# A change to a kernel

A Trainium2 kernel in Tile. Each change is traced through the code before it is run; then its result is given, and at the end why.

## The inputs

From the reference program:

~~~python
D_MODEL = 1024
BATCH = 1
SEQ = 512
DEPTH = 1
HEAD_DIM = 64
N_HEADS_MOBA = 8
N_HEADS_SB = 8
WIDTH_MOBA = N_HEADS_MOBA * HEAD_DIM
WIDTH_SB = N_HEADS_SB * HEAD_DIM
MOBA_BLOCK = 256
MOBA_TOPK = 3
MOBA_Q_CHUNK = 16
SB_Q_BLOCK = 128
REL_BUCKETS = 32
REL_MAX_DIST = 128
NORM_EPS = 1e-6
NEG_INF = -1e30
PROJ_SPLITS = [WIDTH_MOBA] * 4 + [WIDTH_SB] * 4 + [D_MODEL] * 2
IN_WIDTH = sum(PROJ_SPLITS)
SPLIT_POINTS = [int(c) for c in np.cumsum(PROJ_SPLITS)[:-1]]
kernel_name = "hybrid_moba_stickbreaking_block"
_drawn_inputs = setup_inputs
def setup_inputs(seed: int = 0) -> dict:
    key = jax.random.key(seed)
    ks = jax.random.split(key, 10)
    f32 = jnp.float32
    x = jax.random.normal(ks[0], (BATCH, SEQ, D_MODEL), f32)
    norm_w = 1.0 + 0.02 * jax.random.normal(ks[1], (DEPTH, D_MODEL), f32)
    w_in = jax.random.normal(ks[2], (DEPTH, D_MODEL, IN_WIDTH), f32) * D_MODEL ** -0.5
    merge_gate_b = 0.01 * jax.random.normal(ks[3], (DEPTH, 2 * D_MODEL), f32)
    q_norm_w = 1.0 + 0.02 * jax.random.normal(ks[4], (DEPTH, HEAD_DIM), f32)
    k_norm_w = 1.0 + 0.02 * jax.random.normal(ks[5], (DEPTH, HEAD_DIM), f32)
    rel_bias = 0.2 * jax.random.normal(ks[6], (N_HEADS_MOBA, REL_BUCKETS), f32)
    w_up_moba = jax.random.normal(ks[7], (DEPTH, WIDTH_MOBA, D_MODEL), f32) * WIDTH_MOBA ** -0.5
    w_up_sb = jax.random.normal(ks[8], (DEPTH, WIDTH_SB, D_MODEL), f32) * WIDTH_SB ** -0.5
    w_out = jax.random.normal(ks[9], (DEPTH, D_MODEL, D_MODEL), f32) * D_MODEL ** -0.5
    return {"x": x, "norm_w": norm_w, "w_in": w_in, "merge_gate_b": merge_gate_b,
            "q_norm_w": q_norm_w, "k_norm_w": k_norm_w, "rel_bias": rel_bias,
            "w_up_moba": w_up_moba, "w_up_sb": w_up_sb, "w_out": w_out}
def setup_inputs(seed=0):
    import zlib
    import numpy as np
    out = dict(_drawn_inputs(seed))
    spreads = {}
    factors = {'norm_w': 7.659,
     'merge_gate_b': 42.633,
     'q_norm_w': 8.0,
     'k_norm_w': 8.0,
     'rel_bias': 6.823}
    for name, (base, spread) in spreads.items():
        noise = np.random.default_rng([zlib.crc32(name.encode()), seed]).standard_normal(out[name].shape)
        drawn = base * np.exp(spread * noise) if base else spread * noise
        out[name] = __import__('jax').numpy.asarray(drawn.astype(out[name].dtype))
    for name, factor in factors.items():
        out[name] = (out[name] * factor).astype(out[name].dtype)
    return out
~~~

## The kernel

This version passes the check below.

~~~python
from contextlib import ExitStack, nullcontext
import numpy as np
import concourse.bass as bass
import concourse.tile as tile
from concourse import mybir
from concourse._compat import with_exitstack
F32 = mybir.dt.float32
F32R = mybir.dt.float32r
BF16 = mybir.dt.bfloat16
AF = mybir.ActivationFunctionType
ALU = mybir.AluOpType
AX = mybir.AxisListType
P = 128
S = 512
HS = S // 2
D = 1024
KT = D // P
NT = S // P
H = 8
HD = 64
BUCKETS = 32
MAX_DIST = 128
EPS = 1e-6
BIG = 1e30
TW = S + P
SM = 32
WARM = 9
AT = {3: 6, 2: 3, 1: 0, 0: 2}
PQ = 10 * 32
TERMS = {"T1": ("11", "12"), "T2": ("22", "T1"), "T3": ("22", "12"), "T4": ("21", "T2")}
BLOCKS = [b + h for b in ("11", "21", "12", "22") for h in "ab"]
OUT = [b + h for b in ("11", "21", "T2", "T1", "T3", "22", "T4") for h in "ab"]
SUMS = {(4, 1): ("T1a",), (5, 1): ("T1b",), (6, 1): ("T2a",)}
Y_SUMS = {0: ("T2b",), 2: ("T3a", "T3b"), 5: ("T4a", "T4b")}
FRONT = ("g:0", "g:1", "g:2", "g:3", "g:4", "g:5", "g:6")
FILLS = ("q:0", "k:0", "za:0", "",
         "za:1", "q:1", "g:7", "",
         "k:1", "za:2", "g:8", "",
         "q:2", "za:3", "g:9", "",
         "k:2", "q:3", "zb:0", "g:10",
         "zb:1", "k:3", "up:0", "g:11",
         "zb:2", "g:12", "up:1", "g:13",
         "zb:3", "g:14", "up:2", "up:3",
         "g:15")
@with_exitstack
def hybrid_layer(ctx: ExitStack, tc: tile.TileContext, x, xT, w, rel, out):
    nc = tc.nc
    V, A, G, T = nc.vector, nc.scalar, nc.gpsimd, nc.tensor
    PSUM = bass.MemoryType.PSUM
    cp = ctx.enter_context(tc.tile_pool(name="cp", bufs=1))
    wp = ctx.enter_context(tc.tile_pool(name="wp", bufs=3))
    xp = ctx.enter_context(tc.tile_pool(name="xp", bufs=8))
    vp = ctx.enter_context(tc.tile_pool(name="vp", bufs=8))
    gp = ctx.enter_context(tc.tile_pool(name="gp", bufs=30))
    tp = ctx.enter_context(tc.tile_pool(name="tp", bufs=4))
    dp = ctx.enter_context(tc.tile_pool(name="dp", bufs=1, space=bass.MemoryType.DRAM))
    pp = ctx.enter_context(tc.tile_pool(name="pp", bufs=2, space=PSUM))
    BANKS = {"pj": 2, "s": 6}
    def bank(tag, name):
        return pp.tile([P, S], F32, tag=tag, bufs=BANKS[tag], name=name)
    def slot(name, dt=F32):
        return gp.tile([P, S], dt, tag="g", name=name)
    x0 = cp.tile([P, SM + S], F32, name="x0")
    raw0 = wp.tile([P, 1024], F32, tag="wr", bufs=3, name="wr0")
    nc.sync.dma_start(x0[:, :SM + P], xT[:, :SM + P])
    nc.scalar.dma_start(raw0[:, :S], w[0][:, :S])
    warm = tp.tile([P, P], BF16, tag="sx", bufs=2, name="warm")
    V.memset(warm, 0.0)
    half = cp.tile([P, NT], F32, name="half")
    G.memset(half, -0.5)
    spare = cp.tile([P, NT], F32, name="spare")
    A.activation(spare, half, AF.Copy)
    e_dr = dp.tile([H, TW], F32, name="e_dr")
    rb = cp.tile([H, BUCKETS], F32, name="rb")
    sm = x0[:, :SM]
    nw, mb, qw, kw = sm[:, 0:8], sm[:, 8:24], sm[:, 24:25], sm[:, 25:26]
    ahead, low, sums = [], {}, {}
    turn_of = cp.tile([1, 1], F32, name="turn_of")
    WO = w.shape[0] - len(BLOCKS)
    WV, VOUT = 8, [("v", b + h) for b in ("11", "22", "T2", "21", "T3", "T1", "T4") for h in "ab"]
    stream = list(range(WV)) + list(range(16, 16 + len(FRONT))) + VOUT + list(range(16 + len(FRONT), WO)) + OUT
    def block(name, base):
        return w[base + BLOCKS.index(name)]
    def load_v(name, part, after):
        t = vp.tile([P, H // 2, 2, P], F32, tag="v", name=f"v{name}{part}").rearrange("p a b d -> p (a b d)")
        sums["v", name + part] = t
        with tc.issue_after(after):
            return nc.gpsimd.dma_start(t, block(TERMS[name][0] + part, WV)).ins
    def add_v(name, part, after):
        if name == "T4":
            sums["v", "T4" + part] = sums["v", "T2" + part]
        two = TERMS[name][1] if name != "T4" else "21"
        src = sums["v", two + part] if two[0] == "T" else block(two + part, WV)
        with tc.issue_after(after):
            return nc.gpsimd.dma_start(sums["v", name + part], src, accum_op=ALU.add).ins
    def each(step, names, after):
        for name in names:
            for half in "ab":
                after = step(name, half, after)
        return after
    def sum_w(names, done):
        with tc.issue_after(G.tensor_copy(turn_of, done[:1, :1].bitcast(F32)).ins):
            for n in range(2):
                for name in names:
                    if n == 0:
                        sums[name] = vp.tile([P, H // 2, 2, P], F32, tag="v", name=name).rearrange("p a b d -> p (a b d)")
                    blk = TERMS[name[:2]][n]
                    src = sums[blk + name[2]] if blk[0] == "T" else w[WO + BLOCKS.index(blk + name[2])]
                    nc.gpsimd.dma_start(sums[name], src, **({"accum_op": ALU.add} if n else {}))
    count = [0]
    def load_w():
        while len(ahead) < 3 and count[0] < len(stream):
            ahead.append(fetch_w(count[0]))
            count[0] += 1
        return ahead.pop(0)
    def fetch_w(c):
        cuts = ((0, 512), (512, 1024)) if c < 2 else ((0, 1024),)
        item = stream[c]
        if item in sums:
            raw = sums[item]
        else:
            src = w[item] if isinstance(item, int) else block(item[1], WV) if item[0] == "v" else block(item, WO)
            raw = wp.tile([P, 1024], F32, tag="wr", bufs=3, name=f"wr{c}") if c else raw0
            for a, b in cuts:
                if a == 0 and 0 < c < 4:
                    raw_x(2 * c)
                if a or c:
                    nc.sync.dma_start(raw[:, a:b], src[:, a:b])
                if a == 0 and c < 4:
                    for k in (0, 1) if c == 0 else (2 * c + 1,):
                        raw_x(k)
        hi = wp.tile([P, 1024], F32R, tag="wh", name=f"wh{c}")
        lo = wp.tile([P, 1024], F32R, tag="wl", name=f"wl{c}")
        if c == 0:
            low[c] = load_x(0)
        for a, b in cuts:
            A.activation(hi[:, a:b], raw[:, a:b], AF.Copy)
            with tc.issue_after(low[0]) if c == 0 else nullcontext():
                low[c] = V.tensor_tensor(lo[:, a:b], raw[:, a:b], hi[:, a:b].bitcast(F32), op=ALU.subtract).ins
        return hi, lo
    xH, xL = [], []
    xraw = {}
    def raw_x(k):
        if k == 0:
            xraw[k] = x0[:, SM:]
            nc.sync.dma_start(x0[:, SM + P:], xT[:, SM + P:SM + S])
        else:
            xraw[k] = slot(f"xr{k}")
            nc.sync.dma_start(xraw[k], xT[:, SM + k * S:SM + (k + 1) * S])
        if k == 4:
            nc.sync.dma_start(rb, rel)
    def load_x(k):
        raw = xraw[k]
        h = xp.tile([P, S], F32R, tag="xh", name=f"xh{k}")
        l = xp.tile([P, S], F32R, tag="xl", name=f"xl{k}")
        if k == 0:
            for cs in (slice(0, P), slice(P, S)):
                V.tensor_scalar(h[:, cs], raw[:, cs], nw[:, k:k + 1], None, op0=ALU.mult)
        else:
            A.activation(h, raw, AF.Copy, scale=nw[:, k:k + 1])
        last = V.scalar_tensor_tensor(l, raw, nw[:, k:k + 1], h.bitcast(F32), op0=ALU.mult, op1=ALU.subtract)
        xH.append(h)
        xL.append(l)
        return last.ins
    pw = bank("pj", "pwarm")
    for i in range(WARM):
        T.matmul(pw.rearrange("p (i t) -> p i t", t=P), warm, warm.unsqueeze(1).to_broadcast([P, NT, P]),
                 start=True, stop=True)
    GROUPS = (("s", "s", "s", "s"), ("s", "s", "pj", "pj"))
    end, guard = [None], [None]
    def mm3(ps, aH, aL, bH, bL, start, stop, on=False):
        with tc.issue_after(guard[0]) if guard[0] and start else nullcontext():
            T.matmul(ps, aH, bL, start=start, stop=False, skip_group_check=on)
        T.matmul(ps, aL, bH, start=False, stop=False, skip_group_check=on)
        end[0] = T.matmul(ps, aH, bH, start=False, stop=stop, skip_group_check=on).ins
    def section_tc(group, name, first=False, hooks=None):
        ps = [bank(GROUPS[group][t], f"{name}{t}") for t in range(NT)]
        for c in range(4):
            hi, lo = load_w()
            if first:
                for k in (2 * c, 2 * c + 1)[c == 0:]:
                    load_x(k)
            if first and c == 0:
                opening(ps, hi, lo)
            for kk, t in steps(c) if not first or c else ():
                k = 2 * c + kk
                cs = slice(kk * S, (kk + 1) * S)
                ts = slice(t * P, (t + 1) * P)
                mm3(ps[t], xH[k][:, ts], xL[k][:, ts], hi[:, cs], lo[:, cs], k == 0, k == KT - 1)
            if hooks and c in hooks:
                hooks[c]()
        return ps
    def section_k(hooks):
        psr = bank("pj", "psR")
        ps = [bank(GROUPS[1][t], f"ka{t}") for t in range(NT)]
        w_of = [load_w()]
        for c in range(4):
            tiles = ((0, range(3)), (1, range(3)), (0, (3,)), (1, (3,))) if c == 0 else ((c, range(NT)),) if c > 1 else ()
            for n, (cc, ts_of) in enumerate(tiles):
                if cc == len(w_of):
                    w_of.append(load_w())
                hi, lo = w_of[cc]
                for at, (kk, t) in enumerate([(kk, t) for t in ts_of for kk in range(2)] if cc == 3 else
                                             [(kk, t) for kk in range(2) for t in ts_of]):
                    k = 2 * cc + kk
                    cs, ts = slice(kk * S, (kk + 1) * S), slice(t * P, (t + 1) * P)
                    mm3(ps[t], xH[k][:, ts], xL[k][:, ts], hi[:, cs], lo[:, cs], k == 0, k == KT - 1)
                    if c == 0 and n == 1 and at == 0:
                        spread_rows(psr)
            hooks[c]()
        return ps
    def opening(ps, hi, lo):
        for k in range(2):
            for n, (x, y) in enumerate(((xH, hi), (xL, hi), (xH, lo))):
                for t in range(NT):
                    T.matmul(ps[t], x[k][:, t * P:(t + 1) * P], y[:, k * S:(k + 1) * S],
                             start=(k == 0 and n == 0), stop=False)
    def steps(c, n=NT):
        if c == 3:
            return [(kk, i) for i in range(n) for kk in range(2)]
        return [(kk, i) for kk in range(2) for i in range(n)]
    last = {}
    ss = cp.tile([P, 2, NT], F32, name="ss")
    r = cp.tile([P, NT], F32, name="r")
    ms = cp.tile([P, NT], F32, name="ms")
    ones = cp.tile([P, P], F32R, name="ones")
    spare_ones = cp.tile([P, P], F32, name="spare_ones")
    G.memset(spare_ones, 1.0)
    A.activation(ones, spare_ones, AF.Copy)
    def row_norm():
        for t in range(NT):
            for m in range(2):
                xn = slot(f"xn{t}{m}")
                nc.sync.dma_start(xn, x[t * P:(t + 1) * P, m * S:(m + 1) * S])
                A.activation(xn, xn, AF.Square, accum_out=ss[:, m, t:t + 1])
        with tc.issue_after(last["table"]):
            G.tensor_tensor(ms, ss[:, 0, :], ss[:, 1, :], op=ALU.add)
        G.tensor_scalar(ms, ms, 1.0 / D, EPS, op0=ALU.mult, op1=ALU.add)
        G.tensor_tensor(r, ms, half, op=ALU.pow)
    begin = cp.tile([P, S + P + 1], F32, name="begin")
    G.memset(begin, 0.0)
    for cs, base in ((slice(0, S), S - P - 1), (slice(S, S + P + 1), 0)):
        G.affine_select(out=begin[:, cs], in_=begin[:, cs], pattern=[[-1, cs.stop - cs.start]],
                        compare_op=ALU.not_equal, fill=1.0, base=base, channel_multiplier=1)
    short = cp.tile([P, 3, P + 1], F32, name="om_short")
    for n, value in enumerate((1.0, 0.0, 1.0)):
        G.memset(short[:, n, P:], value)
    oms = [cp.tile([P, S + 1], F32, name=f"om{i}") for i in range(2)]
    for om in oms:
        G.memset(om[:, S:], 1.0)
    e_sb = cp.tile([H, TW], F32, name="e_sb")
    G.memset(e_sb, BIG)
    def bias_table():
        for b, m, n in _t5_runs():
            last["table"] = G.tensor_scalar(e_sb[:, m:m + n], rb[:, b:b + 1].to_broadcast([H, n]), -1.0, 1.0,
                                            op0=ALU.mult, op1=ALU.mult).ins
        nc.gpsimd.dma_start(e_dr, e_sb)
    ps_qa = section_tc(0, "qa", first=True, hooks={0: bias_table, 3: row_norm})
    loaded = each(load_v, ("T1", "T2"), G.tensor_scalar(ms, ms, HD * EPS, None, op0=ALU.mult).ins)
    R = cp.tile([P, S], F32, name="R")
    rr = [cp.tile([P, NT], dt, name=f"rr{n}") for n, dt in enumerate((F32R, F32))]
    A.activation(rr[0], r, AF.Copy)
    V.tensor_tensor(rr[1], r, rr[0].bitcast(F32), op=ALU.subtract)
    diag = [slot(f"diag{n}", F32R) for n in range(2)]
    eye = begin[:, S - P - 1:S - 1]
    V.tensor_tensor(diag[0].rearrange("p (t q) -> p t q", t=NT), eye.unsqueeze(1).to_broadcast([P, NT, P]),
                    rr[0].bitcast(F32).unsqueeze(2).to_broadcast([P, NT, P]), op=ALU.mult)
    for t in range(NT):
        A.activation(diag[1][:, t * P:(t + 1) * P], eye, AF.Copy, scale=rr[1][:, t:t + 1])
    def spread_rows(ps):
        T.matmul(ps, ones, diag[1], start=True, stop=False)
        T.matmul(ps, ones, diag[0], start=False, stop=True)
        A.activation(R, ps, AF.Copy)
    def normalize(k):
        raw = xraw[k]
        V.scalar_tensor_tensor(raw, raw, nw[:, k:k + 1], R, op0=ALU.mult, op1=ALU.mult)
        A.activation(xH[k], raw, AF.Copy)
        V.tensor_tensor(xL[k], raw, xH[k].bitcast(F32), op=ALU.subtract)
    mixed = {}
    def mix_x(k):
        a, b = xraw[k], xraw[k + 4]
        left, right = slice(0, HS), slice(HS, S)
        V.tensor_tensor(b[:, right], a[:, right], b[:, right], op=ALU.subtract)
        V.tensor_tensor(a[:, right], a[:, left], a[:, right], op=ALU.subtract)
        V.tensor_tensor(a[:, left], b[:, right], a[:, left], op=ALU.subtract)
        V.tensor_tensor(b[:, left], b[:, left], a[:, left], op=ALU.add)
        h = tp.tile([P, 4 * PQ], F32R, tag="pt", bufs=4, name=f"mx{k}")
        if k < 2:
            l = tp.tile([P, 4 * PQ], F32R, tag="turned", bufs=2, name=f"ml{k}")
            l = [l[:, n * S:(n + 1) * S] for n in range(2)]
        else:
            l = [tp.tile([P, S], F32R, tag=("p3", "sx")[n], bufs=2, name=f"ml{k}{n}") for n in range(2)]
        for n, raw in enumerate((a, b)):
            hi, lo = h[:, n * S:(n + 1) * S], l[n]
            A.activation(hi, raw, AF.Copy)
            V.tensor_tensor(lo, raw, hi.bitcast(F32), op=ALU.subtract)
            for cs, name in ((left, ("S2", "S4")[n]), (right, ("S3", "S1")[n])):
                mixed[name, k] = hi[:, cs], lo[:, cs]
    def load_bias(h):
        bt = oms[h % 2][:, :S]
        nc.sync.dma_start(bt, bass.AP(tensor=e_dr.tensor, offset=e_dr.offset + h * TW, ap=[[1, P], [1, S]]))
        return bt
    def blocks(a):
        return a.rearrange("p (i t) -> p i t", t=P)
    def mirror(a):
        return blocks(a)[:, :, ::-1]
    def head_norm(ps, name, after=None, behind=None):
        st = tp.tile([P, NT, H], F32, tag="st", bufs=2, name=f"{name}st")
        for t in range(NT):
            sq = tp.tile([P, S], F32, tag="sx", bufs=2, name=f"{name}sq{t}")
            A.activation(sq, ps[t], AF.Square)
            V.reduce_sum(st[:, t, :], sq.rearrange("p (h d) -> p h d", h=H), axis=AX.X)
            with tc.issue_after(after) if after else nullcontext():
                G.tensor_scalar(st[:, t, :], st[:, t, :], ms[:, t:t + 1], None, op0=ALU.add)
            last[name] = after = G.tensor_tensor(st[:, t, :], st[:, t, :], half[:, :1].to_broadcast([P, H]),
                                                 op=ALU.pow).ins
            if behind and t in behind:
                after = behind[t](after)
        return st
    def head_rows(ps, name, st):
        rows = []
        for t in range(NT):
            n = slot(f"{name}n{t}")
            V.tensor_tensor(n.rearrange("p (h d) -> p h d", h=H), ps[t].rearrange("p (h d) -> p h d", h=H),
                            st[:, t, :].unsqueeze(2).to_broadcast([P, H, HD]), op=ALU.mult)
            rows.append(n)
        return rows
    def split(ps, name, scale):
        hi, lo = slot(f"{name}h", F32R), slot(f"{name}l", F32R)
        A.activation(hi, ps, AF.Copy, scale=scale)
        V.scalar_tensor_tensor(lo, ps, scale, hi.bitcast(F32), op0=ALU.mult, op1=ALU.subtract)
        return hi, lo
    def flip(rows, name):
        dr = dp.tile([S, S], F32, name=f"{name}dr")
        for half in range(2):
            tr = vp.tile([P, H // 2, 2, P], F32, tag="v", name=f"{name}t{half}")
            tr = tr.rearrange("p a b d -> p (a b d)").rearrange("p (k i r) -> p k i r", k=8, i=NT)
            for i in range(NT):
                V.transpose(tr[:, :, i, :], rows[i][:, half * 256:(half + 1) * 256].rearrange("p (k c) -> p k c", k=8))
            for a in range(4):
                nc.sync.dma_start(bass.AP(tensor=dr.tensor, offset=dr.offset + half * 256 * S + a * P,
                                          ap=[[S, 32], [32 * S, 8], [1, P]]),
                                  tr[a * 32:(a + 1) * 32].rearrange("c k i r -> c k (i r)"))
        return dr
    def fetch(dr, name):
        res = []
        for p in range(H // 2):
            res.append(slot(f"{name}T{p}"))
            with tc.issue_after(summed[-1]):
                nc.gpsimd.dma_start(res[p], dr[p * P:(p + 1) * P, :])
        return res
    def by_block(a):
        return a.rearrange("p i (a r) -> p i a r", a=4)
    def split_flipped(raws, name):
        res = []
        for p, raw in enumerate(raws):
            hi, lo = slot(f"{name}{p}h", F32R), slot(f"{name}{p}l", F32R)
            src = raw.rearrange("p (a i r) -> p i a r", a=4, i=NT)
            h, l = (by_block(blocks(x)) for x in (hi, lo))
            if name == "qa":
                whole = slot(f"{name}{p}")
                A.activation(by_block(mirror(whole)), src, AF.Copy, scale=nqk)
                src, h, l = whole, hi, lo
            A.activation(h, src, AF.Copy)
            V.tensor_tensor(l, src, h.bitcast(F32), op=ALU.subtract)
            res.append((hi, lo))
        return res
    nqk = cp.tile([P, 1], F32, name="nqk")
    G.tensor_scalar(nqk, qw, -HD ** 0.5, kw, op0=ALU.mult, op1=ALU.mult)
    st, qa, ka, summed = {}, [], [], []
    def norm(ps, name, **order):
        st[name] = head_norm(ps, name, **order)
    def spread(ps, name):
        with tc.issue_after(low[count[0] - 2]):
            rows = head_rows(ps, name, st[name])
        flipped[name] = flip(rows, name)
    flipped, raws = {}, {}
    def bring(name):
        raws[name] = fetch(flipped[name], name)
    ps_ka = section_k({0: lambda: norm(ps_qa, "qa", after=loaded, behind={
                                           1: lambda after: each(add_v, ("T1",), after),
                                           3: lambda after: summed.append(each(load_v, ("T3",), each(add_v, ("T2",), after)))}),
                                       1: lambda: (normalize(0), normalize(1)),
                                       2: lambda: (normalize(2), normalize(3)),
                                       3: lambda: (normalize(4), normalize(5), normalize(6), normalize(7),
                                                   spread(ps_qa, "qa"))})
    home = ["s"]
    def chunk_ct(name):
        hi, lo = load_w()
        ps = bank(home[0], name)
        for k in range(KT):
            ks = slice(k * P, (k + 1) * P)
            mm3(ps, hi[:, ks], lo[:, ks], xH[k], xL[k], k == 0, k == KT - 1)
        return ps
    def scores(br, p, q, k, res):
        (qh, ql), (kh, kl) = q[p], k[p]
        for grp in ((3,), (2,), (1, 0)):
            ps = [bank("s", f"s{br}{2 * p + b}{grp[0]}") for b in range(2)]
            c = 0
            for i in grp:
                n = (i + 1) * P
                for m, (x, y) in enumerate(((qh, kl), (ql, kh), (qh, kh))):
                    for b in range(2):
                        o = slice(b * HD, (b + 1) * HD)
                        T.matmul(ps[b][:, c:c + n], x[o, i * P:(i + 1) * P], y[o, :n], start=m == 0, stop=m == 2)
                for b in range(2):
                    res[2 * p + b][i] = ps[b][:, c:c + n]
                c += n
            for b in range(2):
                res[2 * p + b][grp] = ps[b][:, :c]
    def row_tiles(br, h):
        p10 = tp.tile([P, 3 * P], F32, tag="p1", bufs=2, name=f"p{br}{h}1")
        return {3: tp.tile([P, S], F32, tag="p3", bufs=2, name=f"p{br}{h}3"),
                2: tp.tile([P, 3 * P], F32, tag="p2", bufs=2, name=f"p{br}{h}2"),
                1: p10[:, :2 * P], 0: p10[:, 2 * P:], (1, 0): p10}
    def softmax(h, sc, bias):
        rows = row_tiles("a", h)
        m = tp.tile([P, 3, NT], F32, tag="m", bufs=4, name=f"m{h}")
        for two in ((3, 2), (1, 0)):
            for i in two:
                n = (i + 1) * P
                V.tensor_tensor_reduce(rows[i], sc[i], bias[:, S - n:], scale=1.0, scalar=3e38, op0=ALU.add,
                                       op1=ALU.min, accum_out=m[:, 0, i:i + 1])
                A.activation(rows[i], rows[i], AF.Exp, bias=m[:, 0, i:i + 1], scale=-1.0, accum_out=m[:, 1, i:i + 1])
            V.reciprocal(m[:, 2, two[1]:two[0] + 1], m[:, 1, two[1]:two[0] + 1])
            for i in two:
                V.tensor_scalar(rows[i], rows[i], m[:, 2, i:i + 1], None, op0=ALU.mult)
        return rows
    evicted = []
    def stick(h, sc, bias):
        rows = row_tiles("b", h)
        for i in (3, 2):
            n = (i + 1) * P
            om = oms[i - 2]
            with tc.issue_after(evicted[-1]):
                A.activation(om[:, S - n:S], sc[i], AF.Sigmoid, scale=-1.0)
            A.activation(rows[i], sc[i], AF.Sigmoid)
            sx = tp.tile([P, S], F32, tag="sx", bufs=2, name=f"sx{h}{i}")
            V.tensor_tensor_scan(sx[:, n - 1::-1] if n == S else sx[:, :n][:, ::-1], om[:, S + 1 - n:][:, ::-1],
                                 begin[:, S - n:S][:, ::-1], 0.0, op0=ALU.mult, op1=ALU.add)
            V.tensor_tensor(rows[i], rows[i], sx[:, :n], op=ALU.mult)
        z, p = (a.rearrange("p (n c) -> p n c", n=3) for a in (sc[1, 0], rows[1, 0]))
        with tc.issue_after(evicted[-1]):
            A.activation(short[:, :, :P], z, AF.Sigmoid, scale=-1.0)
        A.activation(p, z, AF.Sigmoid)
        n = 3 * (P + 1) - 1
        sx = tp.tile([P, S], F32, tag="sx", bufs=2, name=f"sx{h}1")
        V.tensor_tensor_scan(sx[:, :n][:, ::-1], short.rearrange("p n c -> p (n c)")[:, 1:][:, ::-1],
                             begin[:, S + P + 1 - n:][:, ::-1], 0.0, op0=ALU.mult, op1=ALU.add)
        V.tensor_tensor(p, p, sx[:, :n + 1].rearrange("p (n c) -> p n c", n=3)[:, :, :P], op=ALU.mult)
        return rows
    def turn(br, h, rows):
        turned = tp.tile([P, 4, 10, 32], F32, tag="turned", bufs=2, name=f"turned{br}{h}")
        for i, n in ((3, 4), (2, 3), ((1, 0), 3)):
            at = AT[i if i in (3, 2) else 1]
            V.transpose(turned[:, :, at:at + n, :].rearrange("p q j r -> p j q r"),
                        rows[i].rearrange("p (j q c) -> p j q c", j=n, q=4))
        return turned
    def put(br, h, turned):
        dr = dp.tile([P, 4 * PQ], F32, tag="pd", bufs=4, name=f"pd{br}{h}")
        for a in range(4):
            nc.sync.dma_start(bass.AP(tensor=dr.tensor, offset=dr.offset + a * PQ,
                                      ap=[[4 * PQ, 32], [32 * 4 * PQ, 4], [1, PQ]]),
                              turned[a * 32:(a + 1) * 32].rearrange("c q k r -> c q (k r)"))
        return dr
    def get(br, h, dr):
        pt = tp.tile([P, 4 * PQ], F32, tag="pt", bufs=4, name=f"pt{br}{h}")
        nc.scalar.dma_start(pt, dr)
        return pt
    ocol = {}
    def weighted(tag, br, p, vv, pts):
        po = bank(tag, f"po{br}{p}")
        for j, i, n in ((3, 3, 1), (2, 2, 2), (1, 1, 3), (0, 1, 3), (0, 0, 1)):
            for b in range(2):
                o, c = slice(b * HD, (b + 1) * HD), (2 * p + b) * HD
                at = AT[i] + j
                src = pts[b].rearrange("p (a n r) -> p a n r", a=4, r=32)[:, :, at:at + 3 * (n - 1) + 1:3, :]
                with tc.issue_after(end[0]):
                    guard[0] = T.matmul(po[o, :].rearrange("p (a n r) -> p a n r", a=4, r=32)[:, :, i:i + n, :],
                                        vv[j][:, c:c + HD], src, start=j == NT - 1, stop=j == 0,
                                        skip_group_check=True).ins
        ocol[br, p] = u = slot(f"o{br}{p}")
        dst, z = (by_block((mirror if br == "a" else blocks)(x)) for x in (u, zr[br, p]))
        V.tensor_tensor(dst, po.rearrange("p (a i r) -> p a i r", a=4, i=4).rearrange("p a i r -> p i a r"), z,
                        op=ALU.mult)
    zr, qb, kb = {}, [], []
    def f_z(br, p):
        ps = chunk_ct(f"z{br}{p}")
        zr[br, p] = slot(f"z{br}{p}")
        A.activation(zr[br, p], ps, AF.Sigmoid)
        V.tensor_tensor(zr[br, p], ps, zr[br, p], op=ALU.mult)
    def f_q(p):
        qb.append(split(chunk_ct(f"qb{p}"), f"qb{p}", HD ** -0.5))
    def f_k(p):
        kb.append(split(chunk_ct(f"kb{p}"), f"kb{p}", 1.0))
    gates = {}
    def f_g(i):
        ps = chunk_ct(f"gl{i}")
        g = slot(f"gl{i}")
        evicted.append(A.activation(g, ps, AF.Sigmoid, bias=mb[:, i:i + 1]).ins)
        gates[i] = g
    for i, word in enumerate(FRONT):
        f_g(int(word.split(":")[1]))
        if i == 0:
            norm(ps_ka, "ka", after=summed[0])
            mix_x(0)
        elif i == 1:
            mix_x(1)
            summed.append(each(add_v, ("T3",), last["ka"]))
        elif i == 2:
            bring("qa")
            mix_x(2)
        elif i == 3:
            spread(ps_ka, "ka")
            mix_x(3)
        elif i == 4:
            bring("ka")
        elif i == 5:
            qa.extend(split_flipped(raws["qa"], "qa"))
    def product(ps, a, start):
        for c in range(2):
            hi, lo = load_w()
            for kk, t in ([(kk, t) for kk in range(2) for t in range(2)] if c == 0 else
                          [(kk, t) for t in range(2) for kk in range(2)]):
                k = 2 * c + kk
                ts, cs = slice(t * P, (t + 1) * P), slice(kk * S, (kk + 1) * S)
                mm3(ps[t], a[k][0][:, ts], a[k][1][:, ts], hi[:, cs], lo[:, cs], start and k == 0, k == 3, True)
    def values():
        v_of = {}
        for br in "ab":
            two = [vp.tile([P, H // 2, 2, P], F32, tag="v", name=f"v{br}s{t}").rearrange("p a b d -> p (a b d)")
                   for t in range(2)]
            v_of[br] = [two[t // 2][:, t % 2 * S:(t % 2 + 1) * S] for t in range(NT)]
        a11, a12 = ([(xH[k + d][:, :HS], xL[k + d][:, :HS]) for k in range(4)] for d in (0, 4))
        a22 = [(xH[k + 4][:, HS:], xL[k + 4][:, HS:]) for k in range(4)]
        s1, s2, s3, s4 = ([mixed[f"S{n}", k] for k in range(4)] for n in (1, 2, 3, 4))
        X, Z, Y = ([bank("s", f"v{n}{t}") for t in range(2)] for n in "xzy")
        product(X, a11, True)
        for t in range(2):
            A.activation(v_of["a"][t], X[t], AF.Copy)
        product(Y, s4, True)
        top = [slot(f"vb{t}") for t in range(2)]
        for t in range(2):
            A.activation(top[t], Y[t], AF.Copy)
        product(X, s2, False)
        for t in range(2):
            V.tensor_tensor(top[t], top[t], X[t], op=ALU.subtract)
        each(add_v, ("T4",), last["ka"])
        product(Z, a12, True)
        for t in range(2):
            V.tensor_tensor(v_of["a"][t], Z[t], v_of["a"][t], op=ALU.add)
        ka.extend(split_flipped(raws["ka"], "ka"))
        product(X, s3, False)
        low_b = [slot(f"vc{t}") for t in range(2)]
        for t in range(2):
            A.activation(low_b[t], X[t], AF.Copy)
        Y = [bank("s", f"vw{t}") for t in range(2)]
        product(Y, s1, True)
        for t in range(2):
            V.tensor_tensor(v_of["b"][2 + t], Y[t], low_b[t], op=ALU.subtract)
        for t in range(2):
            V.tensor_tensor(v_of["b"][t], Y[t], top[t], op=ALU.add)
        product(X, a22, False)
        for t in range(2):
            A.activation(v_of["a"][2 + t], X[t], AF.Copy)
        return v_of
    v_of = values()
    oH, oL = {}, {}
    def split_o(br, p):
        u = ocol[br, p]
        oH[br, p] = slot(f"oh{br}{p}", F32R)
        oL[br, p] = slot(f"ol{br}{p}", F32R)
        A.activation(oH[br, p], u, AF.Copy)
        V.tensor_tensor(oL[br, p], u, oH[br, p].bitcast(F32), op=ALU.subtract)
    yH, yL = [], []
    sH, sL, s3 = [], [], []
    def up(br, c):
        hi, lo = load_w()
        us = [bank(home[0] if br == "a" or 2 * c + u > 5 else "s", f"y{br}{2 * c + u}") for u in range(2)]
        order = [(u, p) for u in range(2) for p in range(4)]
        if br == "b" and c == 0:
            order.sort(key=lambda at: (max(at[1], 1), at))
        for u, p in order:
            ks = slice((u * 4 + p) * P, (u * 4 + p + 1) * P)
            mm3(us[u], hi[:, ks], lo[:, ks], oH[br, p], oL[br, p], p == 0, p == 3)
        for u, ps in enumerate(us):
            n = 2 * c + u
            g = gates[n if br == "a" else 8 + n]
            V.tensor_tensor(g, ps, g, op=ALU.mult)
            if br == "b":
                V.tensor_tensor(g, g, gates[n], op=ALU.add)
                split_y(n)
                if n in Y_SUMS:
                    sum_w(Y_SUMS[n], yH[n])
    def split_y(n):
        g = gates[8 + n]
        yH.append(xp.tile([P, S], F32R, tag="xh", name=f"yh{n}"))
        yL.append(xp.tile([P, S], F32R, tag="xl", name=f"yl{n}"))
        part(yH[n], yL[n], g, slice(0, HS))
    def part(hi, lo, raw, cs, at=None):
        at = at or cs
        A.activation(hi[:, at], raw[:, cs], AF.Copy)
        V.tensor_tensor(lo[:, at], raw[:, cs], hi[:, at].bitcast(F32), op=ALU.subtract)
    def sums_21(k):
        d, a, b = gates[k], gates[8 + k], gates[12 + k]
        V.tensor_tensor(d[:, :HS], a[:, :HS], a[:, HS:], op=ALU.subtract)
        V.tensor_tensor(a[:, HS:], a[:, HS:], b[:, HS:], op=ALU.subtract)
        V.tensor_tensor(a[:, :HS], a[:, HS:], a[:, :HS], op=ALU.subtract)
        sH.append(slot(f"sh{k}", F32R))
        sL.append(slot(f"sl{k}", F32R))
        part(sH[k], sL[k], a, slice(0, S))
    def sum_4(k):
        a, b = gates[8 + k], gates[12 + k]
        V.tensor_tensor(b[:, :HS], b[:, :HS], a[:, :HS], op=ALU.add)
        part(yH[k], yL[k], b, slice(0, HS), slice(HS, S))
    def split_3(k):
        t = slot(f"s3{k}", F32R)
        s3.append((t[:, :HS], t[:, HS:]))
        part(*s3[k], gates[k], slice(0, HS))
    make = {"za": lambda i: f_z("a", i), "zb": lambda i: f_z("b", i), "q": f_q, "k": f_k, "g": f_g,
            "up": lambda i: up("a", i)}
    fills = [[(kind, int(i)) for kind, i in (word.split(":") for word in part.split())] for part in FILLS]
    def fill(tag="pj"):
        home[0] = tag
        for kind, i in fills.pop(0):
            make[kind](i)
    PAIRS = [("a", p) for p in range(H // 2)] + [("b", p) for p in range(H // 2)]
    done = {}
    def head(m, b):
        return PAIRS[m][0], 2 * PAIRS[m][1] + b
    def finish(m, tag="s"):
        br, p = PAIRS[m]
        weighted(tag, br, p, v_of[br], [done.pop((m, b)) for b in range(2)])
        split_o(br, p)
    for m, (br, p) in enumerate(PAIRS):
        q, k = (qa, ka) if br == "a" else (qb, kb)
        sc = {h: {} for h in (2 * p, 2 * p + 1)}
        with tc.issue_after(end[0]):
            scores(br, p, q, k, sc)
        if m > 1:
            finish(m - 2, "pj")
        for b in range(2):
            h = 2 * p + b
            bias = load_bias(h) if br == "a" else None
            done[m, b] = put(br, h, turn(br, h, (softmax if br == "a" else stick)(h, sc[h], bias)))
            fill()
            if not b:
                done[m, 0] = get(*head(m, 0), done[m, 0])
        for b in range(2):
            if not b:
                done[m, 1] = get(*head(m, 1), done[m, 1])
            if (m, b) in SUMS:
                sum_w(SUMS[m, b], done[m, b])
            fill("pj" if (b or not fills[1]) and m < 7 else "s")
    fill()
    for m in (6, 7):
        finish(m)
    assert not fills
    for c in range(4):
        up("b", c)
    left, right = slice(0, HS), slice(HS, S)
    A11 = [(yH[k][:, left], yL[k][:, left]) for k in range(4)]
    A12 = [(yH[k + 4][:, left], yL[k + 4][:, left]) for k in range(4)]
    A22 = [(yH[k + 4][:, right], yL[k + 4][:, right]) for k in range(4)]
    S4 = [(yH[k][:, right], yL[k][:, right]) for k in range(4)]
    def rows_of(r, c, t):
        return slice((2 * r + t) * P, (2 * r + t + 1) * P), slice(c * S, (c + 1) * S)
    def residual(r, c):
        res = []
        for t in range(2):
            res.append(slot(f"xres{r}{c}{t}"))
            nc.sync.dma_start(res[t], x[rows_of(r, c, t)])
        return res
    def store(res, r, c, late=True):
        for t in range(2):
            ts, ms = rows_of(r, c, t)
            if late:
                nc.gpsimd.dma_start(res[t], x[ts, ms], accum_op=ALU.add)
            nc.sync.dma_start(out[ts, ms], res[t])
    def take(ps, name):
        res = [slot(f"{name}{t}") for t in range(2)]
        for t in range(2):
            A.activation(res[t], ps[t], AF.Copy)
        return res
    def add(res, a, b, op=ALU.add):
        for t in range(2):
            V.tensor_tensor(res[t], a[t], b[t], op=op)
    X, Z = ([bank("s", f"{n}{t}") for t in range(2)] for n in ("ox", "oz"))
    product(X, A11, True)
    for k in range(4):
        sums_21(k)
        if k == 1:
            r11 = take(X, "r11")
    S1 = [(sH[k][:, right], sL[k][:, right]) for k in range(4)]
    S2 = [(sH[k][:, left], sL[k][:, left]) for k in range(4)]
    product(Z, A12, True)
    add(r11, Z, r11)
    store(r11, 0, 0)
    r12 = residual(0, 1)
    product(X, S2, False)
    for k in range(4):
        split_3(k)
    add(r12, r12, X, ALU.subtract)
    Y = [bank("s", f"oy{t}") for t in range(2)]
    product(Y, S1, True)
    r22 = take(Y, "r22")
    for k in range(4):
        sum_4(k)
    product(X, s3, False)
    for k in range(4, KT):
        part(yH[k], yL[k], gates[8 + k], right)
    add(r22, r22, X, ALU.subtract)
    store(r22, 1, 1)
    r21 = residual(1, 0)
    V.tensor_tensor(r21[1][:, right], X[1][:, right], r21[1][:, right], op=ALU.add)
    product(Y, S4, False)
    add(r12, Y, r12)
    store(r12, 0, 1, False)
    last = bank("pj", "last")
    parts = ((0, X[0], 0, S), (1, X[1], 0, HS), (1, last, HS, S))
    for c in range(2):
        hi, lo = load_w()
        for t, ps, a, b in parts:
            for kk in range(2):
                k = 2 * c + kk
                ts, cs = slice(t * P, (t + 1) * P), slice(kk * S + a, kk * S + b)
                mm3(ps[:, :b - a], A22[k][0][:, ts], A22[k][1][:, ts], hi[:, cs], lo[:, cs], ps is last and k == 0,
                    k == 3, True)
            if c:
                V.tensor_tensor(r21[t][:, a:b], ps[:, :b - a], r21[t][:, a:b], op=ALU.add)
                nc.sync.dma_start(out[(2 + t) * P:(3 + t) * P, a:b], r21[t][:, a:b])
def _t5_runs():
    dist = S - 1 - np.arange(S)
    exact = BUCKETS // 2
    nf = np.maximum(dist, 1).astype(np.float32)
    large = exact + (np.log(nf / np.float32(exact)) / np.float32(np.log(MAX_DIST / exact))
                     * (BUCKETS - exact)).astype(np.int32)
    bucket = np.where(dist < exact, dist, np.minimum(large, BUCKETS - 1))
    edges = [0] + [int(m) for m in np.flatnonzero(np.diff(bucket)) + 1] + [S]
    return [(int(bucket[a]), a, b - a) for a, b in zip(edges, edges[1:])]
def _layout(x, norm_w, w_in, merge_gate_b, q_norm_w, k_norm_w, rel_bias, w_up_moba, w_up_sb, w_out):
    x2 = np.ascontiguousarray(x[0])
    xT = x2.T.reshape(KT, P, S).transpose(1, 0, 2).reshape(P, KT * S)
    win = w_in[0]
    parts = []
    def rows(a):
        parts.append(a.reshape(-1, 2, P, S).transpose(0, 2, 1, 3).reshape(-1, P, 1024))
    def cols(a):
        parts.append(a.reshape(KT, P, -1, P).transpose(2, 1, 0, 3).reshape(-1, P, 1024))
    def cut(c, n=S):
        return win[:, c:c + n]
    def ups(a):
        return a.reshape(4, P, 4, 2, P).transpose(2, 1, 3, 0, 4).reshape(4, P, 1024)
    for c in (0, 512, 1024, 3072):
        rows(cut(c))
    ua, ub = ups(w_up_moba[0]), ups(w_up_sb[0])
    first = {"za": 1536, "g": 4096, "q": 2048, "k": 2560, "zb": 3584}
    for kind, i in (word.split(":") for word in " ".join(FRONT + FILLS).split()):
        if kind == "up":
            parts.append(ua[int(i):int(i) + 1])
        else:
            cols(cut(first[kind] + int(i) * P, P))
    parts.append(ub)
    for m in range(2):
        rows(w_out[0][:, m * S:(m + 1) * S])
    w = np.ascontiguousarray(np.concatenate(parts, axis=0))
    small = np.zeros((P, SM), np.float32)
    small[:, 0:8] = norm_w[0].reshape(KT, P).T
    small[:, 8:24] = merge_gate_b[0].reshape(16, P).T
    small[:, 24] = np.tile(q_norm_w[0], 2)
    small[:, 25] = np.tile(k_norm_w[0], 2)
    xT = np.ascontiguousarray(np.concatenate([small, xT], axis=1))
    return {"x": x2, "xT": xT, "w": w, "rel": np.ascontiguousarray(rel_bias)}
def kernel(**inputs):
    import concourse.bacc as bacc
    from concourse.bass_utils import run_bass_kernel_spmd
    arrays = _layout(**{k: np.asarray(v) for k, v in inputs.items()})
    nc = bacc.Bacc("TRN2", target_bir_lowering=False, num_devices=1,
                   dynamic_dma_scratch_size=1024)
    feeds, args = {}, []
    for name, a in arrays.items():
        feeds[f"in_{name}"] = a
        args.append(nc.dram_tensor(f"in_{name}", a.shape, mybir.dt.from_np(a.dtype), kind="ExternalInput").ap())
    args.append(nc.dram_tensor("out_y", (S, D), F32, kind="ExternalOutput").ap())
    with tile.TileContext(nc) as tc:
        hybrid_layer(tc, *args)
    r = run_bass_kernel_spmd(nc, [feeds], core_ids=[0])
    return r.results[0]["out_y"].reshape(1, S, D)
~~~

## The check

Each version is built for the chip and then run in the instruction-level simulator with its race detector on. The run must end, and the outputs must be finite and agree with the reference within bounds. A version can fail by a data race, a semaphore race, a deadlock, NaN or inf, wrong values, a read of memory that it has not written, or a refusal by the build. The simulator fills memory that was never written with NaN and refuses most reads of bytes that still belong to an earlier tile. Tile gives a tile its slot at its first write; tiles of one tag take their slots in the order in which the code first writes them, while other ready work may be reordered; a deadlock over slots is found when the kernel is built.

## Change 1, to the kernel above

~~~diff
--- before.py
+++ after.py
@@ -33,14 +33,14 @@
 SUMS = {(4, 1): ("T1a",), (5, 1): ("T1b",), (6, 1): ("T2a",)}
 Y_SUMS = {0: ("T2b",), 2: ("T3a", "T3b"), 5: ("T4a", "T4b")}
 FRONT = ("g:0", "g:1", "g:2", "g:3", "g:4", "g:5", "g:6")
-FILLS = ("q:0", "k:0", "za:0", "",
-         "za:1", "q:1", "g:7", "",
-         "k:1", "za:2", "g:8", "",
-         "q:2", "za:3", "g:9", "",
-         "k:2", "q:3", "zb:0", "g:10",
-         "zb:1", "k:3", "up:0", "g:11",
-         "zb:2", "g:12", "up:1", "g:13",
-         "zb:3", "g:14", "up:2", "up:3",
+FILLS = ("za:0", "k:0 q:0", "", "",
+         "za:1", "g:7 q:1", "k:1", "",
+         "za:2", "g:8", "zb:0", "",
+         "za:3", "k:2 q:2", "g:9", "",
+         "zb:1", "g:10", "k:3 q:3", "",
+         "zb:2", "g:11", "up:0", "",
+         "zb:3", "g:12", "up:1", "",
+         "g:13", "g:14", "up:2", "up:3",
          "g:15")
 @with_exitstack
 def hybrid_layer(ctx: ExitStack, tc: tile.TileContext, x, xT, w, rel, out):
@@ -77,33 +77,39 @@
     ahead, low, sums = [], {}, {}
     turn_of = cp.tile([1, 1], F32, name="turn_of")
     WO = w.shape[0] - len(BLOCKS)
-    WV, VOUT = 8, [("v", b + h) for b in ("11", "22", "T2", "21", "T3", "T1", "T4") for h in "ab"]
-    stream = list(range(WV)) + list(range(16, 16 + len(FRONT))) + VOUT + list(range(16 + len(FRONT), WO)) + OUT
-    def block(name, base):
-        return w[base + BLOCKS.index(name)]
-    def load_v(name, part, after):
-        t = vp.tile([P, H // 2, 2, P], F32, tag="v", name=f"v{name}{part}").rearrange("p a b d -> p (a b d)")
-        sums["v", name + part] = t
+    ORDER = {"v": ("11", "22", "T2", "21", "T3", "T1", "T4"), "q": ("11", "T1", "21", "T2", "22", "T3", "T4")}
+    HALVES = {"v": "ab", "q": ("",)}
+    BASE = {"v": 8, "q": 16}
+    VOUT, QOUT = ([(kind, b + h) for b in ORDER[kind] for h in HALVES[kind]] for kind in "vq")
+    stream = list(range(8)) + list(range(20, 20 + len(FRONT))) + VOUT + QOUT + list(range(20 + len(FRONT), WO)) + OUT
+    def block(name, kind):
+        if kind == "q":
+            return w[BASE[kind] + BLOCKS.index(name + "a") // 2]
+        return w[BASE.get(kind, WO) + BLOCKS.index(name)]
+    def wide(name):
+        return vp.tile([P, H // 2, 2, P], F32, tag="v", name=name).rearrange("p a b d -> p (a b d)")
+    def load_sum(kind, name, part, after):
+        sums[kind, name + part] = t = wide(f"{kind}{name}{part}")
         with tc.issue_after(after):
-            return nc.gpsimd.dma_start(t, block(TERMS[name][0] + part, WV)).ins
-    def add_v(name, part, after):
+            return nc.gpsimd.dma_start(t, block(TERMS[name][0] + part, kind)).ins
+    def add_sum(kind, name, part, after):
         if name == "T4":
-            sums["v", "T4" + part] = sums["v", "T2" + part]
+            sums[kind, "T4" + part] = sums[kind, "T2" + part]
         two = TERMS[name][1] if name != "T4" else "21"
-        src = sums["v", two + part] if two[0] == "T" else block(two + part, WV)
+        src = sums[kind, two + part] if two[0] == "T" else block(two + part, kind)
         with tc.issue_after(after):
-            return nc.gpsimd.dma_start(sums["v", name + part], src, accum_op=ALU.add).ins
-    def each(step, names, after):
+            return nc.gpsimd.dma_start(sums[kind, name + part], src, accum_op=ALU.add).ins
+    def each(step, kind, names, after):
         for name in names:
-            for half in "ab":
-                after = step(name, half, after)
+            for half in HALVES[kind]:
+                after = step(kind, name, half, after)
         return after
     def sum_w(names, done):
         with tc.issue_after(G.tensor_copy(turn_of, done[:1, :1].bitcast(F32)).ins):
             for n in range(2):
                 for name in names:
                     if n == 0:
-                        sums[name] = vp.tile([P, H // 2, 2, P], F32, tag="v", name=name).rearrange("p a b d -> p (a b d)")
+                        sums[name] = wide(name)
                     blk = TERMS[name[:2]][n]
                     src = sums[blk + name[2]] if blk[0] == "T" else w[WO + BLOCKS.index(blk + name[2])]
                     nc.gpsimd.dma_start(sums[name], src, **({"accum_op": ALU.add} if n else {}))
@@ -119,7 +125,7 @@
         if item in sums:
             raw = sums[item]
         else:
-            src = w[item] if isinstance(item, int) else block(item[1], WV) if item[0] == "v" else block(item, WO)
+            src = w[item] if isinstance(item, int) else block(item[1], item[0]) if isinstance(item, tuple) else block(item, "o")
             raw = wp.tile([P, 1024], F32, tag="wr", bufs=3, name=f"wr{c}") if c else raw0
             for a, b in cuts:
                 if a == 0 and 0 < c < 4:
@@ -256,7 +262,7 @@
                                             op0=ALU.mult, op1=ALU.mult).ins
         nc.gpsimd.dma_start(e_dr, e_sb)
     ps_qa = section_tc(0, "qa", first=True, hooks={0: bias_table, 3: row_norm})
-    loaded = each(load_v, ("T1", "T2"), G.tensor_scalar(ms, ms, HD * EPS, None, op0=ALU.mult).ins)
+    loaded = each(load_sum, "v", ("T1", "T2"), G.tensor_scalar(ms, ms, HD * EPS, None, op0=ALU.mult).ins)
     R = cp.tile([P, S], F32, name="R")
     rr = [cp.tile([P, NT], dt, name=f"rr{n}") for n, dt in enumerate((F32R, F32))]
     A.activation(rr[0], r, AF.Copy)
@@ -378,8 +384,8 @@
     def bring(name):
         raws[name] = fetch(flipped[name], name)
     ps_ka = section_k({0: lambda: norm(ps_qa, "qa", after=loaded, behind={
-                                           1: lambda after: each(add_v, ("T1",), after),
-                                           3: lambda after: summed.append(each(load_v, ("T3",), each(add_v, ("T2",), after)))}),
+                                           1: lambda after: each(add_sum, "v", ("T1",), after),
+                                           3: lambda after: summed.append(each(load_sum, "v", ("T3",), each(add_sum, "v", ("T2",), after)))}),
                                        1: lambda: (normalize(0), normalize(1)),
                                        2: lambda: (normalize(2), normalize(3)),
                                        3: lambda: (normalize(4), normalize(5), normalize(6), normalize(7),
@@ -490,7 +496,7 @@
         A.activation(zr[br, p], ps, AF.Sigmoid)
         V.tensor_tensor(zr[br, p], ps, zr[br, p], op=ALU.mult)
     def f_q(p):
-        qb.append(split(chunk_ct(f"qb{p}"), f"qb{p}", HD ** -0.5))
+        qb.append(split(q_raw[p // 2][:, p % 2, :], f"qb{p}", HD ** -0.5))
     def f_k(p):
         kb.append(split(chunk_ct(f"kb{p}"), f"kb{p}", 1.0))
     gates = {}
@@ -506,7 +512,7 @@
             mix_x(0)
         elif i == 1:
             mix_x(1)
-            summed.append(each(add_v, ("T3",), last["ka"]))
+            summed.append(each(add_sum, "v", ("T3",), last["ka"]))
         elif i == 2:
             bring("qa")
             mix_x(2)
@@ -525,15 +531,15 @@
                 k = 2 * c + kk
                 ts, cs = slice(t * P, (t + 1) * P), slice(kk * S, (kk + 1) * S)
                 mm3(ps[t], a[k][0][:, ts], a[k][1][:, ts], hi[:, cs], lo[:, cs], start and k == 0, k == 3, True)
+    a11, a12 = ([(xH[k + d][:, :HS], xL[k + d][:, :HS]) for k in range(4)] for d in (0, 4))
+    a22 = [(xH[k + 4][:, HS:], xL[k + 4][:, HS:]) for k in range(4)]
+    s1, s2, s3, s4 = ([mixed[f"S{n}", k] for k in range(4)] for n in (1, 2, 3, 4))
     def values():
         v_of = {}
         for br in "ab":
             two = [vp.tile([P, H // 2, 2, P], F32, tag="v", name=f"v{br}s{t}").rearrange("p a b d -> p (a b d)")
                    for t in range(2)]
             v_of[br] = [two[t // 2][:, t % 2 * S:(t % 2 + 1) * S] for t in range(NT)]
-        a11, a12 = ([(xH[k + d][:, :HS], xL[k + d][:, :HS]) for k in range(4)] for d in (0, 4))
-        a22 = [(xH[k + 4][:, HS:], xL[k + 4][:, HS:]) for k in range(4)]
-        s1, s2, s3, s4 = ([mixed[f"S{n}", k] for k in range(4)] for n in (1, 2, 3, 4))
         X, Z, Y = ([bank("s", f"v{n}{t}") for t in range(2)] for n in "xzy")
         product(X, a11, True)
         for t in range(2):
@@ -545,7 +551,7 @@
         product(X, s2, False)
         for t in range(2):
             V.tensor_tensor(top[t], top[t], X[t], op=ALU.subtract)
-        each(add_v, ("T4",), last["ka"])
+        summed.append(each(add_sum, "v", ("T4",), last["ka"]))
         product(Z, a12, True)
         for t in range(2):
             V.tensor_tensor(v_of["a"][t], Z[t], v_of["a"][t], op=ALU.add)
@@ -554,17 +560,50 @@
         low_b = [slot(f"vc{t}") for t in range(2)]
         for t in range(2):
             A.activation(low_b[t], X[t], AF.Copy)
+        summed.append(each(add_sum, "q", ("T1",), each(load_sum, "q", ("T1",), summed[-1])))
         Y = [bank("s", f"vw{t}") for t in range(2)]
         product(Y, s1, True)
         for t in range(2):
             V.tensor_tensor(v_of["b"][2 + t], Y[t], low_b[t], op=ALU.subtract)
         for t in range(2):
             V.tensor_tensor(v_of["b"][t], Y[t], top[t], op=ALU.add)
+        summed.append(each(add_sum, "q", ("T2",), each(load_sum, "q", ("T2",), summed[-1])))
         product(X, a22, False)
         for t in range(2):
             A.activation(v_of["a"][2 + t], X[t], AF.Copy)
         return v_of
     v_of = values()
+    def product_ct(ps, a, start):
+        hi, lo = load_w()
+        for n in range(2):
+            for k in range(4):
+                ks = slice((2 * k + n) * P, (2 * k + n + 1) * P)
+                mm3(ps[:, n * HS:(n + 1) * HS], hi[:, ks], lo[:, ks], *a[k], start and n + k == 0, k == 3, True)
+    def queries():
+        q = [wide(f"qb{c}").rearrange("p (n t) -> p n t", n=2) for c in range(2)]
+        q11, q21, q12, q22 = (q[c][:, :, r * HS:(r + 1) * HS] for c in range(2) for r in range(2))
+        def cols(ps):
+            return ps.rearrange("p (n t) -> p n t", n=2)
+        X, D, Z, Y, E = (bank("s", f"q{n}") for n in "xdzye")
+        product_ct(X, a11, True)
+        A.activation(q11, cols(X), AF.Copy)
+        product_ct(D, s1, True)
+        A.activation(q22, cols(D), AF.Copy)
+        summed.append(each(add_sum, "q", ("T3",), each(load_sum, "q", ("T3",), summed[-1])))
+        product_ct(Z, a12, True)
+        V.tensor_tensor(q11, cols(Z), q11, op=ALU.add)
+        product_ct(X, s2, False)
+        V.tensor_tensor(q12, q22, cols(X), op=ALU.subtract)
+        each(add_sum, "q", ("T4",), summed[-1])
+        product_ct(Y, s4, True)
+        V.tensor_tensor(q12, cols(Y), q12, op=ALU.add)
+        product_ct(X, s3, False)
+        V.tensor_tensor(q22, q22, cols(X), op=ALU.subtract)
+        A.activation(q21, cols(X), AF.Copy)
+        product_ct(E, a22, True)
+        V.tensor_tensor(q21, cols(E), q21, op=ALU.add)
+        return q
+    q_raw = queries()
     oH, oL = {}, {}
     def split_o(br, p):
         u = ocol[br, p]
@@ -621,8 +660,8 @@
             "up": lambda i: up("a", i)}
     fills = [[(kind, int(i)) for kind, i in (word.split(":") for word in part.split())] for part in FILLS]
     def fill(tag="pj"):
-        home[0] = tag
         for kind, i in fills.pop(0):
+            home[0] = "s" if kind == "up" else tag
             make[kind](i)
     PAIRS = [("a", p) for p in range(H // 2)] + [("b", p) for p in range(H // 2)]
     done = {}
@@ -754,11 +793,15 @@
     for c in (0, 512, 1024, 3072):
         rows(cut(c))
     ua, ub = ups(w_up_moba[0]), ups(w_up_sb[0])
-    first = {"za": 1536, "g": 4096, "q": 2048, "k": 2560, "zb": 3584}
+    for c in range(0, S, HS):
+        for k in range(2):
+            block = win[k * S:(k + 1) * S, 2048 + c:2048 + c + HS]
+            parts.append(block.reshape(4, P, HS).transpose(1, 0, 2).reshape(1, P, 1024))
+    first = {"za": 1536, "g": 4096, "k": 2560, "zb": 3584}
     for kind, i in (word.split(":") for word in " ".join(FRONT + FILLS).split()):
         if kind == "up":
             parts.append(ua[int(i):int(i) + 1])
-        else:
+        elif kind in first:
             cols(cut(first[kind] + int(i) * P, P))
     parts.append(ub)
     for m in range(2):
~~~

### Trace

1. Hunks in order.
- FILLS: `q:p` stays as a word but no longer loads weights; fills reordered; still 33 entries.
- Stream: four q blocks at w[16..19], FRONT moves to 20; `load_sum`/`add_sum` take a kind; `wide` allocates tag "v" (8 slots).
- `fetch_w`: tuple items go to `block(name, kind)`.
- Calls of `each` renamed.
- `f_q` splits from SBUF `q_raw` instead of a PSUM chunk.
- a11..s4 hoisted to kernel level.
- `values` gains the q T1 and T2 sums; new `product_ct`, `queries` (five "s" banks, two more "v" tiles, q T3).
- `fill`: `up("a")` now uses "s" banks.
- `_layout`: q blocks added, q columns dropped.

2. Layout. Parts 0..15 are the four `rows` cuts; then (c=0,k=0), (0,1), (256,0), (256,1) give 16..19 = W11, W21, W12, W22. `BLOCKS.index(name+"a")//2` gives 11→0, 21→1, 12→2, 22→3, which matches. A block holds [p, k*256+col], and `ks=(2k+n)*P` is k*256+n*128, also matching. `BASE.get("o", WO)` is WO. Kernel and layout both skip a weight load for `q`. FILLS loads: za 4, zb 4, k 4, g 7..15, up 4, all present once.

3. Lookup timing, `if item in sums`. `load_w` fills `ahead` to 3 and pops, so the call for item n fetches n+2. VOUT is 15..28, QOUT 29..35 = 11, T1, 21, T2, 22, T3, T4.
- qT1 (30) is fetched by the call for 28, in the last `product(X, a22)`; registered and added before `product(Y, s1)`.
- qT2 (32) by the call for 30; done in `values`.
- qT3 (34) by the call for 32, `product_ct(X, s2)`; done after `product_ct(D, s1)`.
- qT4 (35) by the call for 33, `product_ct(Y, s4)`; `add_sum T4` stands just before it. qT2 was split into hi/lo at call 30, so the in-place add follows those reads in trace order.

Every sum is complete before its fetch.

4. Algebra. From `mix_x`: S1=A12−A22 written per k as a.right−b.right; precisely, with a=[A11;A21], b=[A12;A22]: b.right=A21−A22 (name S1), a.right=A11−A21 (S3), a.left=A21−A22−A11 (S2), b.left=A12+S2 (S4). Weights: T1=W11+W12, T2=W22+T1, T3=W22+W12, T4=W21+T2... is the pairing right? TERMS is unchanged, but block names depend on layout: in `rows` cuts for v, "11" is K rows 0..511 of va, "21" K rows 512.., "12" vb top, the same convention. The q order consumes (a11,11), (s1,T1), (a12,21), (s2,T2), (s4,22), (s3,T3), (a22,T4); v consumes (a11,11), (s4,22), (s2,T2), (a12,21), (s3,T3), (s1,T1), (a22,T4), the same pairs. Checks:
- q11=A11W11+A12W21, correct.
- q12=S1T1−(A11W11+S2T2)+S4W22. S1T1−S2T2 = S1T1−S2T1−S2W22 = A11T1−S2W22. So A11W12+(S4−S2)W22 = A11W12+A12W22, correct.
- q22=S1T1−A11W11−S2T2−S3T3 = A11W12−S2W22−(A11−A21)(W22+W12) = A21W12+A22W22, correct.
- X=A11W11+S2T2+S3T3 = S1T1−q22 = A21W11−A22(W11+W12+W22); adding A22·T4 gives A21W11+A22W21, correct.

`q[c][:, n, r*HS:]` with the generator order c,r gives q11,q21,q12,q22 = column half c, token half r; `q_raw[p//2][:, p%2, :]` is pair p.

5. PSUM bits in `product_ct`. start is set only at n+k=0. The Trainium skill, "PSUM — Partial Sum Buffer", states that first_mm clears the bits over the whole bank, so n=1 overwrites at its first matmul, one of the two working idioms; later `start=False` rounds on X add. Each Vector op has one PSUM input. Banks: X,D,Z,Y,E ≤ 6, the earlier values banks have all readers in `values`.

6. Tag "v", 8 slots, live count at each first write, trace order.
- vT1a,b, vT2a,b, vT3a,b: 6. qa flip 2 (freed after DMA), ka flip 2, freed.
- vas0: 7. vT2 becomes T4, live until fetch of 27, 28. vT3 (23, 24) is fetched during calls 21, 22, then freed: 5 (T1ab, T2ab, vas0). vT1a,b fetched at calls 23, 24, freed: 3.
- qT1: 4; vbs1, vbs0: 6; call 26 fetches 28, freeing T4: live vas0, vbs0, vbs1, qT1; qT2: 5; call 28 frees qT1; vas1: 5.
- qb0: 6; qb1: 7; qT3: 8. Freed at call 32; qT2 at call 33: 6.
- qb0 frees after q:1 (fill 5), qb1 after q:3 (fill 18, m=4 third fill).
- SUMS: at m=4, b=1, T1a: live vas0,1, vbs0,1 plus T1a; fits.
Peak 8, and qT3 waits only on earlier-traced work, so no cycle here.

7. Tags "pt", "turned", "p3", "sx" hold `mixed`; now read until `queries` ends, before the attention loop, and nothing between allocates those tags (`norm ka` precedes `mix_x(3)`).

8. Fill order against readers. scores(m=4) needs qb0,kb0 (fill 1); m=5 pair 1 (fills 5, 6); m=6 pair 2 (13); m=7 pair 3 (18). Append order ascending. finish(m−2) at m=2..5 needs za0..3 (fills 0,4,8,12); zb0 (10), zb1 (16) at m=6,7; zb2,3 (20,24). up:0 at fill 22 (m=5) needs finish(3), issued at the start of m=5. Gates 0..7 precede; g up to 15 by fill 32.

9. `up("a")` on "s". At fill 22 both heads' score banks have all readers traced earlier, so two banks free up. Same at 26, 30, 31. Next `scores` needs 6 banks; up's are freed by the gate multiply.

10. Hoisted `s3`. The later `sH, sL, s3 = [], [], []` rebinds after `queries()` ran; closed.

11. Tag "g", 30 slots, the pressure point. Before attention: gates 0..6 (7), qa 8, ka 8: 23; xraw, top, low_b freed. m=0: za0 24, kb0 26, qb0 28; pair a0 freed after scores: 24. m=1 (−4 = 20): za1, g7, qb1, kb1: 26. m=2 (22): o, oh, ol, less o, za0: 23; za2, g8, zb0: 26. m=3 (22): finish 23; za3, kb2, qb2, g9: 29. m=4 (−4 = 25): finish peaks 27, settles 26; zb1, g10, kb3, qb3: 32? Adding: 27, 28, 30, then qb3 needs 31 and 32. Recount at the end of m=3: gates 0..9 10, qb0-2 6, kb0-2 6, oa0,1 4, za2, za3, zb0 3: 29. m=4: less qb0,kb0 25; oa2 +2 −za2 26; zb1 27; g10 28; kb3 30; qb3h finds no slot.

12. Can a slot free without qb3? In this kernel the order of first writes within a tag binds only the tiles of that tag. It can run ahead of the split of qb3, freeing 4. Its banks were freed by stick(m=4). No cycle. Later: after m=5 scores 28; finish(3) in order: u 29, za3 freed, oh, ol 30, u freed 29; zb2 30; g11 needs a slot. scores(m=6) is issued after `end[0]` from up:0, whose gate multiply writes existing tiles. up:0's weights follow g11's in the stream, but g11's "pj" bank merely stays held; up uses "s". up:0 runs, scores(6) frees 4 once "s" banks free, without any g write. m=6: g11 27, finish(4) 28 (peak 29), zb3 29, g12 30; up:1, scores(7) free 4; finish(5) 27, g13, g14 29; up:2,3 free oa 8. The move of up to "s" is what opens this path.

13. Weighing. Algebra, indices and PSUM bits close. The riskiest point is the "g" overshoot at qb3 and g11, which resolves only through reordering of scores ahead of waiting evictions; `home[0] = "s" if kind == "up" else tag` closes it. A slot deadlock at build is the residual risk; a pass is forecast.

Verdict before the run: it passes the check (chance of passing: 66 in 100).

### Result

The version passed the check. It also gave the right result on a Trainium2 chip.

## Why change 1 passed

A near version deadlocked:

~~~text
DeadlockException: Deadlock detected!
Tile qT3_1326 (needed by I-1327, InstDMACopy from kernel.py::94) is waiting for a slot of tag 'v' of pool 'vp' (bufs=8); all of that tag's slots are held by qT1_1179, qT2_1220, qb0_1261, qb1_1262, vas0_969, vas1_970, vbs0_971, vbs1_972.
Tile wr39_1603 (needed by I-1604, InstDMACopy from kernel.py::134) is waiting for a slot of tag 'wr' of pool 'wp' (bufs=3); all of that tag's slots are held by wr36_1418, wr37_1450, wr38_1539.
If the tiles on a line above must be live at the same time, raise bufs= for their tag or give some of them another tag.
  line 829, in kernel: with tile.TileContext(nc) as tc:
~~~

From that version to this one:

~~~diff
--- before.py
+++ after.py
@@ -78,8 +78,8 @@
     turn_of = cp.tile([1, 1], F32, name="turn_of")
     WO = w.shape[0] - len(BLOCKS)
-    SEVEN = ("11", "22", "T2", "21", "T3", "T1", "T4")
+    ORDER = {"v": ("11", "22", "T2", "21", "T3", "T1", "T4"), "q": ("11", "T1", "21", "T2", "22", "T3", "T4")}
     HALVES = {"v": "ab", "q": ("",)}
     BASE = {"v": 8, "q": 16}
-    VOUT, QOUT = ([(kind, b + h) for b in SEVEN for h in HALVES[kind]] for kind in "vq")
+    VOUT, QOUT = ([(kind, b + h) for b in ORDER[kind] for h in HALVES[kind]] for kind in "vq")
     stream = list(range(8)) + list(range(20, 20 + len(FRONT))) + VOUT + QOUT + list(range(20 + len(FRONT), WO)) + OUT
     def block(name, kind):
@@ -585,23 +585,22 @@
         def cols(ps):
             return ps.rearrange("p (n t) -> p n t", n=2)
-        X, Y, Z = (bank("s", f"q{n}") for n in "xyz")
+        X, D, Z, Y, E = (bank("s", f"q{n}") for n in "xdzye")
         product_ct(X, a11, True)
         A.activation(q11, cols(X), AF.Copy)
-        product_ct(Y, s4, True)
-        A.activation(q12, cols(Y), AF.Copy)
+        product_ct(D, s1, True)
+        A.activation(q22, cols(D), AF.Copy)
         summed.append(each(add_sum, "q", ("T3",), each(load_sum, "q", ("T3",), summed[-1])))
-        product_ct(X, s2, False)
-        V.tensor_tensor(q12, q12, cols(X), op=ALU.subtract)
-        each(add_sum, "q", ("T4",), summed[-1])
         product_ct(Z, a12, True)
         V.tensor_tensor(q11, cols(Z), q11, op=ALU.add)
+        product_ct(X, s2, False)
+        V.tensor_tensor(q12, q22, cols(X), op=ALU.subtract)
+        each(add_sum, "q", ("T4",), summed[-1])
+        product_ct(Y, s4, True)
+        V.tensor_tensor(q12, cols(Y), q12, op=ALU.add)
         product_ct(X, s3, False)
-        A.activation(q22, cols(X), AF.Copy)
-        Y = bank("s", "qw")
-        product_ct(Y, s1, True)
-        V.tensor_tensor(q22, cols(Y), q22, op=ALU.subtract)
-        V.tensor_tensor(q12, cols(Y), q12, op=ALU.add)
-        product_ct(X, a22, False)
+        V.tensor_tensor(q22, q22, cols(X), op=ALU.subtract)
         A.activation(q21, cols(X), AF.Copy)
+        product_ct(E, a22, True)
+        V.tensor_tensor(q21, cols(E), q21, op=ALU.add)
         return q
     q_raw = queries()
~~~

The place that the message names is tag "v" of pool `vp` (bufs=8) at `each(load_sum, "q", ("T3",), summed[-1])` in `queries`. The deciding rule comes from the code and the check's slot rule: a summed tile is held until `fetch_w` splits it into "wh"/"wl", tiles of those tags are first written in stream order, and the `load_w` call for item n fetches n+2.

With `"q": ("11", "T1", "21", "T2", "22", "T3", "T4")` and `product_ct(D, s1, True)` second, qT1 is item 30. Call 28, the last in `values`, splits it. When qT3 loads, seven tiles are live (vas0, vas1, vbs0, vbs1, qT2, qb0, qb1), and qT3 takes the eighth slot.

The near version used `SEVEN` for q, making T3 item 33, T1 item 34 and T4 item 35. The message lists those seven plus qT1_1179 as holders while qT3_1326 waits. qT1 is split only after qT3. qT2 becomes T4, whose add is issued after qT3's add. The qb, vas and vbs tiles last into the attention loop. No slot can free. The wait of wr39_1603 is likely the stream backing up behind this.

The second hunk re-pairs products with the new order: q21 = X + A22·T4 through bank E. The chip run confirms the values.

The trace in hindsight. Step 6 decided it: qT3 is the eighth "v" tile, since call 28 frees qT1.

False steps:
- Step 4, "S1=A12−A22": S1 is A21−A22, corrected in place.
- Step 6, "vbs1, vbs0: 6": calls 25 and 26 free vT4a and vT4b first, so 4.
- Step 11, "za0 24, kb0 26, qb0 28": `scores` precedes the fills, so 20, 22, 24.

The "g" counts of 32 at qb3 and 31 at g11 recount correctly; the pass settles that they resolve. Step 12's "what opens this path" and step 13's closing line are a guess, not run: with "pj", both `us` banks might take the one free bank in turn. Step 1's "now uses" and step 12's "move of up to "s"" are also false: with the old FILLS, `fill("pj" if (b or not fills[1]) and m < 7 else "s")` already gave every `up` "s", and the new line only keeps it there where the next fill is empty.

To carry over. When a change adds pre-summed weight tiles to a shared pool tag, count the live tiles at each new first write, taking each release from the stream position where the prefetch splits the tile. Check that some holder is released by work that does not come after the waiting tile in the stream.
